# Attention value product in split float32r: operand buffers, their placement, and the handshakes between ScalarE, VectorE and TensorE

A Trainium2 kernel in raw Bass, reviewed for correctness before it was run.

## The reference

~~~python
import math
import jax, jax.numpy as jnp
from jax import lax
import numpy as np
D_MODEL = 2048
BATCH = 1
SEQ = 256
DEPTH = 1
SSM_GROUP = 16
SSM_WIDTH = D_MODEL // 2
SSM_GROUPS = SSM_WIDTH // SSM_GROUP
SSM_STATE = 64
DT_MIN = 0.001
DT_MAX = 0.1
N_HEADS = 16
QK_NOPE = 128
QK_ROPE = 64
V_HEAD = 128
Q_LORA = 512
KV_LORA = 512
ROPE_THETA = 10000.0
BLOCK_Q = 128
N_BRANCHES = 2
GATE_WIDTH = N_BRANCHES * D_MODEL
IN_WIDTH = SSM_WIDTH + Q_LORA + KV_LORA + QK_ROPE + GATE_WIDTH
D_FF = -(-8 * D_MODEL // (3 * 256)) * 256
DEEPNORM_ALPHA = (2.0 * DEPTH) ** 0.25
DEEPNORM_BETA = (8.0 * DEPTH) ** -0.25
LN_EPS = 1e-5
RMS_EPS = 1e-6
kernel_name = "hybrid_s5_mla_gated_deepnorm"
def layer_norm(x, g, b):
    x32 = x.astype(jnp.float32)
    mu = jnp.mean(x32, axis=-1, keepdims=True)
    var = jnp.mean(jnp.square(x32 - mu), axis=-1, keepdims=True)
    y = (x32 - mu) * lax.rsqrt(var + LN_EPS) * g.astype(jnp.float32) + b.astype(jnp.float32)
    return y.astype(x.dtype)
def rms_norm(x, g):
    x32 = x.astype(jnp.float32)
    y = x32 * lax.rsqrt(jnp.mean(jnp.square(x32), axis=-1, keepdims=True) + RMS_EPS)
    return (y * g.astype(jnp.float32)).astype(x.dtype)
def rope_tables(positions):
    inv_freq = 1.0 / (ROPE_THETA ** (jnp.arange(0, QK_ROPE, 2, dtype=jnp.float32) / QK_ROPE))
    ang = positions.astype(jnp.float32)[..., None] * inv_freq
    return jnp.cos(ang), jnp.sin(ang)
def apply_rope(t, cos, sin):
    t32 = t.astype(jnp.float32)
    t1, t2 = jnp.split(t32, 2, axis=-1)
    out = jnp.concatenate([t1 * cos - t2 * sin, t1 * sin + t2 * cos], axis=-1)
    return out.astype(t.dtype)
def s5_scan(u, lam_re, lam_im, log_dt, b_re, b_im, c_re, c_im, d_skip):
    f32 = jnp.float32
    bsz, seq, _ = u.shape
    u32 = u.astype(f32).reshape(bsz, seq, SSM_GROUPS, SSM_GROUP)
    lam_re = lam_re.astype(f32)
    lam_im = lam_im.astype(f32)
    dt = jnp.exp(log_dt.astype(f32))[:, None]
    mag = jnp.exp(lam_re * dt)
    ang = lam_im * dt
    abar_re = mag * jnp.cos(ang)
    abar_im = mag * jnp.sin(ang)
    den = jnp.square(lam_re) + jnp.square(lam_im)
    num_re = abar_re - 1.0
    coef_re = (num_re * lam_re + abar_im * lam_im) / den
    coef_im = (abar_im * lam_re - num_re * lam_im) / den
    b_re = b_re.astype(f32)
    b_im = b_im.astype(f32)
    bbar_re = coef_re[..., None] * b_re - coef_im[..., None] * b_im
    bbar_im = coef_re[..., None] * b_im + coef_im[..., None] * b_re
    bu_re = jnp.einsum('bsgp,gnp->bsgn', u32, bbar_re)
    bu_im = jnp.einsum('bsgp,gnp->bsgn', u32, bbar_im)
    a_re = jnp.broadcast_to(abar_re, bu_re.shape)
    a_im = jnp.broadcast_to(abar_im, bu_im.shape)
    def combine(left, right):
        ar1, ai1, br1, bi1 = left
        ar2, ai2, br2, bi2 = right
        ar = ar1 * ar2 - ai1 * ai2
        ai = ar1 * ai2 + ai1 * ar2
        br = ar2 * br1 - ai2 * bi1 + br2
        bi = ar2 * bi1 + ai2 * br1 + bi2
        return ar, ai, br, bi
    _, _, st_re, st_im = lax.associative_scan(combine, (a_re, a_im, bu_re, bu_im), axis=1)
    y = (jnp.einsum('bsgn,gpn->bsgp', st_re, c_re.astype(f32))
         - jnp.einsum('bsgn,gpn->bsgp', st_im, c_im.astype(f32))
         + d_skip.astype(f32) * u32)
    return y.reshape(bsz, seq, SSM_WIDTH).astype(u.dtype)
def mla_attention(q_nope, q_rope, k_nope, k_rope, v):
    bsz, seq = q_nope.shape[:2]
    n_blocks = seq // BLOCK_Q
    scale = 1.0 / math.sqrt(QK_NOPE + QK_ROPE)
    qn_b = q_nope.reshape(bsz, n_blocks, BLOCK_Q, N_HEADS, QK_NOPE).transpose(1, 0, 2, 3, 4)
    qr_b = q_rope.reshape(bsz, n_blocks, BLOCK_Q, N_HEADS, QK_ROPE).transpose(1, 0, 2, 3, 4)
    key_pos = jnp.arange(seq)
    def attend(args):
        blk, qn, qr = args
        s = (jnp.einsum('bqhd,bkhd->bhqk', qn, k_nope)
             + jnp.einsum('bqhr,bkr->bhqk', qr, k_rope)).astype(jnp.float32) * scale
        q_pos = blk * BLOCK_Q + jnp.arange(BLOCK_Q)
        mask = key_pos[None, :] <= q_pos[:, None]
        s = jnp.where(mask[None, None], s, -jnp.inf)
        p = jax.nn.softmax(s, axis=-1).astype(v.dtype)
        return jnp.einsum('bhqk,bkhd->bqhd', p, v)
    o = lax.map(attend, (jnp.arange(n_blocks), qn_b, qr_b))
    return o.transpose(1, 0, 2, 3, 4).reshape(bsz, seq, N_HEADS * V_HEAD)
def setup_inputs(seed: int = 0) -> dict:
    key = jax.random.key(seed)
    ks = jax.random.split(key, 26)
    f32 = jnp.float32
    L = DEPTH
    def nrm(k, shape, scale):
        return jax.random.normal(k, shape, f32) * scale
    x = jax.random.normal(ks[0], (BATCH, SEQ, D_MODEL), f32)
    offset = jax.random.randint(ks[1], (BATCH, 1), 0, 4096, dtype=jnp.int32)
    positions = offset + jnp.arange(SEQ, dtype=jnp.int32)[None, :]
    w_in = nrm(ks[2], (L, D_MODEL, IN_WIDTH), D_MODEL ** -0.5)
    ssm_lambda_re = -0.5 + nrm(ks[3], (L, SSM_GROUPS, SSM_STATE), 0.01)
    ssm_lambda_im = (math.pi * jnp.arange(SSM_STATE, dtype=f32))[None, None, :] + nrm(ks[4], (L, SSM_GROUPS, SSM_STATE), 0.01)
    ssm_log_dt = jax.random.uniform(ks[5], (L, SSM_GROUPS), f32, math.log(DT_MIN), math.log(DT_MAX))
    ssm_b_re = nrm(ks[6], (L, SSM_GROUPS, SSM_STATE, SSM_GROUP), (2.0 * SSM_GROUP) ** -0.5)
    ssm_b_im = nrm(ks[7], (L, SSM_GROUPS, SSM_STATE, SSM_GROUP), (2.0 * SSM_GROUP) ** -0.5)
    ssm_c_re = nrm(ks[8], (L, SSM_GROUPS, SSM_GROUP, SSM_STATE), (2.0 * SSM_STATE) ** -0.5)
    ssm_c_im = nrm(ks[9], (L, SSM_GROUPS, SSM_GROUP, SSM_STATE), (2.0 * SSM_STATE) ** -0.5)
    ssm_d = nrm(ks[10], (L, SSM_GROUPS, SSM_GROUP), 1.0)
    w_glu = nrm(ks[11], (L, SSM_WIDTH, 2 * D_MODEL), SSM_WIDTH ** -0.5)
    q_norm_g = 1.0 + nrm(ks[12], (L, Q_LORA), 0.02)
    w_uq = nrm(ks[13], (L, Q_LORA, N_HEADS * (QK_NOPE + QK_ROPE)), Q_LORA ** -0.5)
    kv_norm_g = 1.0 + nrm(ks[14], (L, KV_LORA), 0.02)
    w_ukv = nrm(ks[15], (L, KV_LORA, N_HEADS * (QK_NOPE + V_HEAD)), KV_LORA ** -0.5)
    w_out = nrm(ks[16], (L, D_MODEL, D_MODEL), DEEPNORM_BETA * D_MODEL ** -0.5)
    ln1_g = 1.0 + nrm(ks[17], (L, D_MODEL), 0.02)
    ln1_b = nrm(ks[18], (L, D_MODEL), 0.02)
    w_ffn_gate = nrm(ks[19], (L, D_MODEL, D_FF), D_MODEL ** -0.5)
    w_ffn_up = nrm(ks[20], (L, D_MODEL, D_FF), D_MODEL ** -0.5)
    w_ffn_down = nrm(ks[21], (L, D_FF, D_MODEL), DEEPNORM_BETA * D_FF ** -0.5)
    ln2_g = 1.0 + nrm(ks[22], (L, D_MODEL), 0.02)
    ln2_b = nrm(ks[23], (L, D_MODEL), 0.02)
    return {
        "x": x, "positions": positions, "w_in": w_in,
        "ssm_lambda_re": ssm_lambda_re, "ssm_lambda_im": ssm_lambda_im, "ssm_log_dt": ssm_log_dt,
        "ssm_b_re": ssm_b_re, "ssm_b_im": ssm_b_im, "ssm_c_re": ssm_c_re, "ssm_c_im": ssm_c_im,
        "ssm_d": ssm_d, "w_glu": w_glu,
        "q_norm_g": q_norm_g, "w_uq": w_uq, "kv_norm_g": kv_norm_g, "w_ukv": w_ukv,
        "w_out": w_out, "ln1_g": ln1_g, "ln1_b": ln1_b,
        "w_ffn_gate": w_ffn_gate, "w_ffn_up": w_ffn_up, "w_ffn_down": w_ffn_down,
        "ln2_g": ln2_g, "ln2_b": ln2_b,
    }
def reference(x, positions, w_in, ssm_lambda_re, ssm_lambda_im, ssm_log_dt, ssm_b_re, ssm_b_im,
              ssm_c_re, ssm_c_im, ssm_d, w_glu, q_norm_g, w_uq, kv_norm_g, w_ukv, w_out,
              ln1_g, ln1_b, w_ffn_gate, w_ffn_up, w_ffn_down, ln2_g, ln2_b):
    bsz, seq, _ = x.shape
    cos, sin = rope_tables(positions)
    cos_h, sin_h = cos[:, :, None, :], sin[:, :, None, :]
    split_at = [SSM_WIDTH, SSM_WIDTH + Q_LORA, SSM_WIDTH + Q_LORA + KV_LORA,
                SSM_WIDTH + Q_LORA + KV_LORA + QK_ROPE]
    h = x
    for l in range(DEPTH):
        z = h @ w_in[l]
        u_ssm, c_q, c_kv, k_rope_raw, gate_logits = jnp.split(z, split_at, axis=-1)
        y_ssm = s5_scan(u_ssm, ssm_lambda_re[l], ssm_lambda_im[l], ssm_log_dt[l], ssm_b_re[l],
                        ssm_b_im[l], ssm_c_re[l], ssm_c_im[l], ssm_d[l])
        glu_a, glu_b = jnp.split(jax.nn.gelu(y_ssm) @ w_glu[l], 2, axis=-1)
        ssm_out = glu_a * jax.nn.sigmoid(glu_b)
        q = (rms_norm(c_q, q_norm_g[l]) @ w_uq[l]).reshape(bsz, seq, N_HEADS, QK_NOPE + QK_ROPE)
        q_nope, q_rope = jnp.split(q, [QK_NOPE], axis=-1)
        q_rope = apply_rope(q_rope, cos_h, sin_h)
        kv = (rms_norm(c_kv, kv_norm_g[l]) @ w_ukv[l]).reshape(bsz, seq, N_HEADS, QK_NOPE + V_HEAD)
        k_nope, v = jnp.split(kv, [QK_NOPE], axis=-1)
        k_rope = apply_rope(k_rope_raw, cos, sin)
        mla_out = mla_attention(q_nope, q_rope, k_nope, k_rope, v)
        g_ssm, g_mla = jnp.split(jax.nn.sigmoid(gate_logits), 2, axis=-1)
        mix = (g_ssm * ssm_out + g_mla * mla_out) @ w_out[l]
        h = layer_norm(DEEPNORM_ALPHA * h + mix, ln1_g[l], ln1_b[l])
        ffn = (jax.nn.silu(h @ w_ffn_gate[l]) * (h @ w_ffn_up[l])) @ w_ffn_down[l]
        h = layer_norm(DEEPNORM_ALPHA * h + ffn, ln2_g[l], ln2_b[l])
    return h
_drawn_inputs = setup_inputs
def setup_inputs(seed=0):
    import zlib
    import numpy as np
    out = dict(_drawn_inputs(seed))
    spreads = {}
    factors = {'ssm_lambda_re': 64.0,
     'ssm_lambda_im': 64.0,
     'ssm_log_dt': 64.0,
     'ssm_b_re': 64.0,
     'ssm_b_im': 64.0,
     'ssm_c_re': 64.0,
     'ssm_c_im': 64.0,
     'q_norm_g': 8.0,
     'kv_norm_g': 8.0,
     'ln1_g': 2.712,
     'ln1_b': 2.727,
     'ln2_g': 7.985,
     'ln2_b': 8.155}
    for name, (base, spread) in spreads.items():
        noise = np.random.default_rng([zlib.crc32(name.encode()), seed]).standard_normal(out[name].shape)
        drawn = base * np.exp(spread * noise) if base else spread * noise
        out[name] = __import__('jax').numpy.asarray(drawn.astype(out[name].dtype))
    for name, factor in factors.items():
        out[name] = (out[name] * factor).astype(out[name].dtype)
    return out
~~~

## The kernel before

This version passed the check below.

Parts that the change does not touch are left out, as marked.

~~~python
from contextlib import ExitStack
import numpy as np
import concourse.bass as bass
from concourse import mybir
P = 128
TOK = 256
D = 2048
SSM_W, LORA, ROPE, HEADS = 1024, 512, 64, 16
GROUP, STATE = 16, 64
D_FF = 5632
ALPHA = 2.0 ** 0.25
LN_EPS, RMS_EPS = 1e-5, 1e-6
SM_SCALE = 1.0 / (192.0 ** 0.5)
KT = D // P
FT = D_FF // P
UT = SSM_W // P
CT = LORA // P
SLAB = 8 * P
RING = 4
HG = HEADS // 4
PAIRS = SSM_W // (2 * GROUP)
STEP = 4
HALF = STEP * GROUP
NC = TOK // STEP
PT = PAIRS // HG
FRONT0, FRONT_PER, FRONT_TURNS = 2, 4, 9
HEAD0 = FRONT_PER * FRONT_TURNS
HEAD_PER, HEAD_HOLE = 24, 5
GLU0 = HEAD0 + HEAD_PER * HG
GLU_PER = 4
OUT0 = GLU0 + GLU_PER * 8
OUT_PER = 8
EARLY = 4
FFN0 = OUT0 + OUT_PER * 4 - EARLY
FFN_PER, FFN_TURNS = 8, FT // 2
DOWN0 = FFN0 + FFN_PER * FFN_TURNS
DOWN_PER = 22
HEAD_REAL = HEAD_PER - 1
# ... lines 39 to 43 left out
C_ID, C_MASK, C_T, C_ONES, C_INVF, C_HALFPI, C_RMSEPS, C_LNEPS = 0, 128, 384, 640, 768, 769, 770, 771
C_N = 772
P_CG, P_D, P_G1, P_B1 = 0, 8, 16, 32
P_N = 48
FOLD_AT = 112
MAGIC = 12582912.0
TWO_PI = 6.283185
INV_2PI = 0.15915494309189535
PI_A, PI_B, PI_C = 6.28125, 1.93500518798828125e-3, 3.0199159819567e-07
NEG = -1.0e30
# ... lines 54 to 56 left out
ALU = mybir.AluOpType
ACT = mybir.ActivationFunctionType
DVE_HEAD = tuple(k for k in range(HEAD_PER) if k != HEAD_HOLE)
N_DVE = len(DVE_HEAD)
LO_HEAD = HEAD0
LO_GLU = LO_HEAD + HG * N_DVE
HEAD_TILES = 8
FREE0 = (8, 8)
GATHER_SP = 20
U_AT, Y_AT = (4, 6, 7, 8, 9), tuple(range(12, 23))
DVE_HEAD_STEPS = 62
DVE_GLU_STEPS = 2
DVE_OUT_STEPS = 2
# ... lines 70 to 83 left out
def build(nc, slabs, x, pos, consts, cols, ssm, ssm_b, ssm_c, ln_rows, out):
    with ExitStack() as ctx:
        def sem(name):
            return ctx.enter_context(nc.semaphore(name))
# ... lines 88 to 122 left out
        hT = folded_input("hT", a1, KT)
        a2 = a1 + 32800
        kmat = at("kmat", a2, [P, PT, HALF])
        tmp = at("tmp", a2, [P, 4, TOK])
        a3 = beyond(a2 + 4096, 0)
        act = at("act", a3, [P, FT, 2, TOK], F32R)
        o = a3
        mla = at("mla", o, [P, KT, TOK])
        xrow = at("xrow", o, [P, 2, D]); o += 16384
        gate = at("gate", o, [P, KT, TOK]); o += 16384
        ustage = at("ustage", a3 + 16384, [P, UT, STEP, NC])
        zT = at("zT", o, [P, 10, TOK])
        tmpB = at("tmpB", o, [P, 7, TOK])
        qT = at("qT", o, [P, 4, TOK])
        kT = at("kT", o + 4096, [P, 4, TOK]); o += 10240
        u4 = at("u4", o, [P, PAIRS, NC + 1]); o += PAIRS * (NC + 1) * 4
        d4 = at("d4", o, [P, 4, UT]); o += 128
        yb = at("yb", o, [P, UT, STEP, NC])
        wtmpB = at("wtmpB", o, [P, 4, (STEP - 1) * PT * GROUP])
        turn = at("turn", o, [P, 2, TOK])
        wb = at("wb", o, [P, PT, 2, STATE])
        power = at("power", o + 6144, [P, 2, 6, PAIRS]); o += 8192
        yT = folded_input("yT", beyond(o, FOLD_AT - 16), UT)
        ca = at("ca", o, [P, 2, PT, HALF + GROUP])
        wbase = at("wbase", o + 5120, [P, 2, PT, 2 * GROUP]); o += 8192
        bbar = at("bbar", o, [P, 2, PAIRS, GROUP]); o += 4096
        cP = at("cP", o, [P, PAIRS, 2, GROUP]); o += 4096 + 128
        prob = at("prob", o, [P, 384]); o += 1536
        probT = at("probT", o, [P, 384]); o += 1536
        ropecs = at("ropecs", o, [P, 2, TOK]); o += 2048
        sp = at("ssm_small", o, [P, 12, PAIRS]); o += 1536
        vT = at("vT", o, [P, 2, 4 * P]); o += 4096
        qr = at("qr", o, [P, 2, TOK]); o += 2048
        theta = at("theta", o, [P, PAIRS]); o += 4 * PAIRS
        assert o <= a3 + FT * 2 * TOK * 4 <= nc.sbuf_usable_end
        early = a3 + FT * TOK * 8 - 3 * EARLY * SLAB * 4
        eraw = at("eraw", early, [P, EARLY, SLAB])
        ehi = at("ehi", early + EARLY * SLAB * 4, [P, EARLY, SLAB], F32R)
        elo = at("elo", early + 2 * EARLY * SLAB * 4, [P, EARLY, SLAB], F32R)
        lnrow = at("lnrow", a1, [P, D], F32R)
        scol = at("scol", a2, [P, 2, P], F32R)
        srow = at("srow", a2 + 1024, [P, 2, P], F32R)
        rdiag = at("rdiag", a2 + 2048, [P, 2, P])
        stats1 = at("stats1", a2 + 3072, [P, 5, 6])
        bpar = at("bpar", a1, [P, 2, PAIRS, GROUP])
        bprod = at("bprod", a1 + 4096, [P, 4, PAIRS * GROUP])
        posi = at("posi", a2, [P, TOK], I32)
        ang = at("ang", a2 + 1024, [P, 3, TOK])
        squares = at("squares", half_way + 8192, [P, 8, TOK])
        sqsum = at("sqsum", a1 + 4096, [P, 2, TOK])
        rinv = at("rinv", a2, [P, 2, TOK])
        ps = ctx.enter_context(nc.psum_tensor("ps", [P, 8, 512], F32))
        GEMM, BU, YP, SC, TP, OP = 0, 2, 4, 5, 6, 7
        SCORE = (SC, YP, SC, BU + 1)
        H_BANK = (2, 3, 4, 5, 6, 7, 1, 0)
# ... lines 178 to 194 left out
        ssm_exp, ssm_phase, ssm_trig = sem("ssm_exp"), sem("ssm_phase"), sem("ssm_trig")
        rope_phase, rope_trig = sem("rope_phase"), sem("rope_trig")
        warm_ready, sq_sum = sem("warm_ready"), sem("sq_sum")
        sq_ready, ss_psum, rms_root, c_ready, c_hi, c_lo = (sem(n) for n in (
            "sq_ready", "ss_psum", "rms_root", "c_ready", "c_hi", "c_lo"))
        phase_ready, trig_ready, bu_psum, rotated, states_ready = (
            sem(n) for n in ("phase_ready", "trig_ready", "bu_psum", "rotated", "states_ready"))
        base_zero, u_zero, k_zero, in_u, in_d, in_y = (sem(n) for n in (
            "base_zero", "u_zero", "k_zero", "in_u", "in_d", "in_y"))
        last_u = sem("last_u")
        in_u_po, in_y_po = [sem(f"in_u_po{n}") for n in range(2)], sem("in_y_po")
        b_base, c_base, b_powers, c_powers, wt_psum, wb_ready, k_psum, k_ready, y_psum, y_ready = (sem(n) for n in (
            "b_base", "c_base", "b_powers", "c_powers", "wt_psum", "wb_ready", "k_psum", "k_ready", "y_psum", "y_ready"))
        qk_ready, scores, max_ready, exp_done, prob_ready, pt_psum, pt_copied = (
            sem(n) for n in ("qk_ready", "scores", "max_ready", "exp_done", "prob_ready",
                             "pt_psum", "pt_copied"))
        odd_parts = sem("odd_parts")
        o_psum, o_read, v_ready = sem("o_psum"), sem("o_read"), sem("v_ready")
        y_act, y_hi, y_lo = sem("y_act"), sem("y_hi"), sem("y_lo")
        glu_tanh, mix_sum, mix_hi, mix_lo = (sem(n) for n in (
            "glu_tanh", "mix_sum", "mix_hi", "mix_lo"))
        var_ready, root_ready, normed, h_psum, h_dve, h_act, h_hi, h_lo, h_rows = (sem(n) for n in (
            "var_ready", "root_ready", "normed", "h_psum", "h_dve", "h_act", "h_hi", "h_lo", "h_rows"))
        ffn_silu, ffn_prod, act_hi, act_lo, out_ready = (sem(n) for n in (
            "ffn_silu", "ffn_prod", "act_hi", "act_lo", "out_ready"))
        out_split, last_half = sem("out_split"), sem("last_half")
        lnrow_hi, lnrow_lo, split_done, s_ready, s_psum, s_copied, diag_ready, x_psum, out_act = (sem(n) for n in (
            "lnrow_hi", "lnrow_lo", "split_done", "s_ready", "s_psum", "s_copied", "diag_ready", "x_psum", "out_act"))
        def half_of(h):
            return slice(HALF * h, HALF * h + HALF)
        def by_parity(a):
            return a.rearrange("p (m a) k -> p m a k", a=2)
        def spread_piece(eng, b, q, g, done, m0=0, m1=UT):
            h = g ^ (q % 2)
            eng.dma_start(u4[HALF * h + GROUP * b:HALF * h + GROUP * b + GROUP, 4 * m0 + q:4 * m1:4, 1:NC + 1],
                          ustage[32 * q + GROUP * g:32 * q + GROUP * g + GROUP, m0:m1, b, :]).then_inc(done, 16)
        def gather_piece(eng, m0, m1, p, done):
# ... lines 232 to 238 left out
        def _(sy):
# ... lines 240 to 252 left out
            def load_half(n, s, h, done):
                cut = slice(h * 512, h * 512 + 512)
                sy.dma_start(raw[:, s:s + 1, cut], slabs[n:n + 1, :, cut].rearrange("a p n -> p a n")).then_inc(done, 16)
            def first_slab(n, s):
                sy.dma_start(raw[:, s:s + 1, :], slabs[n:n + 1].rearrange("a p n -> p a n")
# ... lines 258 to 415 left out
        def _(ac):
            st = Steps(ac, act_step)
            def high(i, start, per, k, hole=(), empty=0):
# ... lines 419 to 427 left out
                while (k + 1 + empty) % per in hole:
                    empty += 1
                nc.scalar.activation(whi[:, s, :], raw[:, s, :], ACT.Copy).then_inc(hi_ready, 1 + empty)
            def round_part(s, c0, c1):
                return nc.scalar.activation(whi[:, s, c0:c1], raw[:, s, c0:c1], ACT.Copy)
# ... lines 433 to 448 left out
            for k in range(8):
                ac.wait_ge(xt_psum, k + 1)
                nc.scalar.activation(xT[:, 2 * k:2 * k + 2, 0, :],
                                     ps[:, 2 + k % 6, :].rearrange("p (a t) -> p a t", a=2), ACT.Copy).then_inc(xt_hi, 1)
                if k in (1, 2, 3):
                    first_high(k - 1)
# ... lines 455 to 459 left out
            def front_copy(i, e, slot):
                ac.wait_ge(slab_used, FRONT0 + (3 + e if isinstance(i, int) and i == 0 else i * 4 + 2 * e + 2))
                nc.scalar.activation(zT[:, bass.ds(slot, 1), :], ps[:, e:e + 1, 0:TOK], ACT.Copy).then_inc(tile_free[e], 1)
            def u_copy(m):
                e = (m + 1) % 2
                ac.wait_ge(slab_used, FRONT0 + 2 * m + 20)
                nc.scalar.activation(ustage[:, m, :, :].rearrange("p j k -> p k j"),
                                     ps[:, e if m < UT - 1 else YP, 0:TOK].rearrange("p (k j) -> p k j", j=STEP), ACT.Copy
                                     ).then_inc(tile_free[e] if m < UT - 1 else last_u, 1)
            for e in range(2):
# ... lines 470 to 481 left out
            ac.wait_ge(ssm_phase, 2)
            nc.scalar.activation(sp[:, 5, :], theta[:, 0:PAIRS], ACT.Sin, scale=TWO_PI).then_inc(ssm_trig, 1)
            st(nc.scalar.activation(sp[:, 6, :], theta[:, 0:PAIRS], ACT.Abs))
            st.wait()
            nc.scalar.activation(sp[:, 6, :], sp[:, 6, :], ACT.Sin, scale=-TWO_PI,
# ... lines 487 to 519 left out
            for m in range(8):
                ac.wait_ge(c_ready, m + 1)
                nc.scalar.activation(cT[:, m, 0, :], zT[:, m, :], ACT.Copy).then_inc(c_hi, 1)
                if m == 3:
                    high(6, FRONT0, FRONT_PER, RING + 2)
# ... lines 525 to 550 left out
            def y_high(m):
                ac.wait_ge(y_act, 1 if m < UT - 2 else 2)
                ac.wait_ge(y_psum, HG)
                nc.scalar.activation(yT[:, m, 0, :].rearrange("p (k j) -> p j k", j=STEP), yb[:, m], ACT.Copy).then_inc(y_hi, 1)
            def head_turn(i, last=False):
                def hp(k):
                    high(i, HEAD0, HEAD_PER, k, (HEAD_HOLE,))
                def latent(k, to, h):
                    if h % 2 == 0:
                        ac.wait_ge(half_done, i * 6 + (k + h // 2 + 1))
                    else:
                        ac.wait_ge(slab_used, i * HEAD_PER + (HEAD0 + k + h // 2 + 1))
                    nc.scalar.activation(to[:, h, :], ps[:, h % 2, 0:TOK], ACT.Copy).then_inc(tile_free[h % 2], 1)
                def exps(h):
                    ac.wait_ge(max_ready, i * 4 + h + 1)
                    nc.scalar.activation(prob[:, 0:P], prob[:, 0:P], ACT.Exp, bias=sm[:, 2:3], scale=SM_SCALE,
                                         accum_out=sm[:, 4:5]).then_inc(exp_done, 1)
                    nc.scalar.activation(prob[:, P:384], prob[:, P:384], ACT.Exp, bias=sm[:, 3:4], scale=SM_SCALE,
                                         accum_out=sm[:, 5:6]).then_inc(exp_done, 1)
                def tanh_gate(g):
                    ac.wait_ge(slab_used, i * HEAD_PER + (HEAD0 + 10 + 2 * g))
                    if g == 4:
                        ac.wait_ge(in_u, 16 * 16)
                        ac.wait_ge(in_u_po[1], 16 * 16)
                    to = mla[:, bass.ds(i * 4 + g, 1), :] if g < 4 else gate[:, bass.ds(i * 4 + g - 4, 1), :]
                    nc.scalar.activation(to, ps[:, g % 2:g % 2 + 1, 0:TOK], ACT.Tanh, scale=0.5).then_inc(tile_free[g % 2], 1)
                def copy_pt(h):
                    ac.wait_ge(pt_psum, i * 4 + h + 1)
                    nc.scalar.activation(probT[:], ps[:, TP, 0:384], ACT.Copy).then_inc(pt_copied, 1)
                def base():
                    ac.wait_ge(y_ready, i + 1)
                    ac.wait_ge(base_zero, 1)
                    b_ = bbar[:, :, bass.ds(i * PT, PT), :]
                    nc.scalar.activation(wpad[:, :, 0:PT, HALF - GROUP:HALF], b_, ACT.Copy).then_inc(b_base, 1)
                    nc.scalar.activation(wpad[half_of(1), :, PT:PT + 1, HALF - GROUP:HALF],
                                         bbar[half_of(1), :, bass.ds(i * PT, 1), :], ACT.Copy).then_inc(b_base, 1)
                    nc.scalar.activation(wbase[:, :, :, 0:GROUP], b_, ACT.Copy).then_inc(b_base, 1)
                    nc.scalar.activation(ca[:, :, :, 0:GROUP].rearrange("p c n x -> p n c x"),
                                         cP[:, bass.ds(i * PT, PT), :, :], ACT.Copy).then_inc(c_base, 1)
                def weights_out(g):
                    ac.wait_ge(wt_psum, i * 2 + 2)
                    nc.scalar.activation(wb[:, :, g, :], ps[:, BU + g, :].rearrange("p (n s) -> p n s", n=PT), ACT.Copy
                                         ).then_inc(wb_ready, 1)
                def kernel_out():
                    ac.wait_ge(k_zero, 1)
                    ac.wait_ge(k_psum, i + 1)
                    for a in range(2):
                        for h in range(2):
                            from_ = ps[HALF * h:HALF * h + 32, (YP, SC)[a], 0:256].rearrange("p (m k) -> p m k", k=HALF)
                            for e in range(2):
                                nc.scalar.activation(by_parity(kmat[HALF * h + 32 * e:HALF * h + 32 * e + 32])[:, :, a, 32 * e:HALF],
                                                     from_[:, :, 0:HALF - 32 * e], ACT.Copy).then_inc(k_ready, 1)
                def values_out():
                    for t in range(2):
                        if t == 0:
                            ac.wait_ge(half_done, i * 6 + 6)
                        else:
                            ac.wait_ge(slab_used, i * HEAD_PER + HEAD0 + 8)
                        nc.scalar.activation(vT[:, t, :], ps[:, TP + t, :], ACT.Copy).then_inc(v_ready, 1)
                latent(0, qT, 0)
                latent(0, qT, 1)
                hp(4)
                latent(0, qT, 2)
                latent(0, qT, 3)
                base()
                latent(2, kT, 0)
                latent(2, kT, 1)
                hp(6)
                latent(2, kT, 2)
                latent(2, kT, 3)
                hp(7)
                weights_out(0)
                weights_out(1)
                kernel_out()
                hp(8)
                trig(i, 0)
                trig(i, 1)
# ... lines 628 to 654 left out
            def mix_high(kt, e):
                ac.wait_ge(mix_sum, kt + 1)
                nc.scalar.activation(mixT[:, bass.ds(kt, 1), 0, :], tmpB[:, 4 + e:5 + e, :], ACT.Copy, scale=0.5).then_inc(mix_hi, 1)
            def glu_turn(i, first):
                if not first:
# ... lines 660 to 666 left out
                gate_tanh(i, 1)
            glu_turn(0, True)
            with ac.Fori(1, 8) as i:
                glu_turn(i, False)
# ... lines 671 to 680 left out
            for k in range(RING):
                high(3, OUT0, OUT_PER, k + RING)
                ac.wait_ge(early_ready[k], 16)
                nc.scalar.activation(ehi[:, k, :], eraw[:, k, :], ACT.Copy).then_inc(early_hi, 1)
            first_root()
            norm_root(0, 1)
# ... lines 687 to 700 left out
            for k in range(KT):
                if k % 4 < 2:
                    ac.wait_ge(h_dve, k // 4 * 2 + k % 2 + 1)
                else:
                    ac.wait_ge(h_act, k // 4 * 2 + k % 2 + 1)
                nc.scalar.activation(hT[:, k, 0, :], tmp[:, k % 4, :], ACT.Copy).then_inc(h_hi, 1)
                if k % 4 < 2:
                    scale(k + 2)
            def ffn_turn(i, first):
                for e in range(2):
# ... lines 711 to 721 left out
                    ac.wait_ge(ffn_prod, i * 2 + e + 1)
                    nc.scalar.activation(act[:, bass.ds(i * 2 + e, 1), 0, :], tmp[:, 3:4, :], ACT.Copy).then_inc(act_hi, 1)
            ffn_turn(0, True)
            with ac.Fori(1, FFN_TURNS) as i:
                ffn_turn(i, False)
            ac.wait_ge(in_gb, 80)
            for k in range(4):
                high(0, DOWN0, 4, k + RING)
                half, cut = slice(64 * (k // 2), 64 * (k // 2) + 64), slice(1024 * (k % 2), 1024 * (k % 2) + 1024)
                ac.wait_ge(slab_used, DOWN0)
                nc.scalar.activation(lnrow[half, cut], gb[half, k // 2, cut], ACT.Copy).then_inc(lnrow_hi, 1)
            with ac.Fori(1, DOWN_PER - 1) as i:
                for k in range(4):
                    high(i, DOWN0, 4, k + RING)
            first_root()
            def s_copy(t, bank):
                ac.wait_ge(s_psum, t + 1)
                nc.scalar.activation(srow[:, t, :], ps[:, bank, 0:P], ACT.Copy).then_inc(s_copied, 1)
            def out_copy(t, n, bank, count):
                ac.wait_ge(x_psum, count)
                nc.scalar.activation(rows[:, t, n * 512:n * 512 + 512], ps[:, bank, :], ACT.Copy).then_inc(out_act, 1)
            norm_root(0, 3)
            s_copy(0, 7)
# ... lines 745 to 752 left out
        def _(pe):
# ... lines 754 to 831 left out
            pe.wait_ge(xt_lo, 8)
            fold_tile(0, 0, 4, xT, range(12, 16), False, True).then_inc(slab_used, 1)
            pe.wait_ge(lo_dve, FRONT0 + 4)
            fold_tile(1, 1, 0, xT, range(8, 16), False, True).then_inc(slab_used, 1)
            front_turn(1)
            with pe.Fori(2, 6) as i:
                front_turn(i)
            pe.wait_ge(in_cst, 16)
            for n in range(2):
                pe.wait_ge(sq_sum, n + 1)
                mm(ps[:, SC + n, 0:TOK], cst[:, C_ONES:C_ONES + P], sqsum[:, n, :], start=True, stop=True).then_inc(ss_psum, 1)
            with pe.Fori(6, FRONT_TURNS - 1) as i:
                front_turn(i)
# ... lines 845 to 847 left out
            for i in range(HG):
                def evicted(b, n):
                    pe.wait_ge(tile_free[b], i * HEAD_TILES + (FREE0[b] + n))
                def latent_tiles(k, n0, n_tiles, src0, extra=0):
                    head_low(i, k)
                    for b in range(n_tiles):
                        evicted(b % 2, n0 + b // 2)
                        ins = fold_tile(b % 2, k % RING, CT * b, cT, range(src0, src0 + CT), True, True)
                        if b < n_tiles - 1:
                            ins.then_inc(half_done, 1)
# ... lines 858 to 873 left out
                def kernels():
# ... lines 875 to 880 left out
                    for m in range(PT // 2):
                        for first, cols_, n_cols in ((0, 0, GROUP), (1, GROUP, 3 * GROUP)):
                            for c in range(2):
                                for a in range(2):
                                    n = 2 * m + a
                                    for g in range(2):
                                        h = g ^ a
                                        weight = wpad[half_of(g), c, n, HALF - 32:HALF] if first else wbase[half_of(g), c, n, :]
                                        ins = mm(ps[HALF * h:HALF * h + 32, (YP, SC)[a], m * HALF + cols_:m * HALF + cols_ + n_cols],
                                                 weight, ca[half_of(g), c, n, 0:n_cols], start=(c == 0), stop=(c == 1))
                    ins.then_inc(k_psum, 1)
                def b_product():
# ... lines 893 to 895 left out
                    for m in range(PT // 2):
                        for c in range(2):
                            for a, g in ((0, 0), (0, 1), (1, 0), (1, 1)):
                                h = g ^ a
                                slot = (m - (1 if a == 0 and g == 1 else 0)) % (PT // 2)
                                ins = mm(ps[half_of(g), BU + a, c * 256 + m * NC:c * 256 + (m + 1) * NC],
                                         wb[half_of(h), c * 4 + slot, g, :], u4[half_of(h), i * PT + 2 * m + a, 0:NC],
                                         start=True, stop=True)
                    ins.then_inc(bu_psum, 1)
                def kernel_part(m, a, start):
                    n = 2 * m + a
                    for h in range(2):
                        ins = mm(ps[half_of(h), (BU, YP)[a], m * NC:(m + 1) * NC], kmat[half_of(h), n, :],
                                 u4[half_of(h), i * PT + n, 1:NC + 1], start=start, stop=False)
                    return ins
# ... lines 911 to 915 left out
                def y_product():
                    pe.wait_ge(odd_parts, i + 1)
                    pe.wait_ge(states_ready, i * 2 + 2)
                    def state_part(m, a, c):
                        n = 2 * m + a
                        for g in range(2):
                            ins = mm(ps[half_of(g ^ a), (BU, YP)[a], m * NC:(m + 1) * NC], ca[half_of(g), c, n, GROUP:GROUP + HALF],
                                     prod[half_of(g), 2 * c + 1, n * NC:(n + 1) * NC], start=False,
                                     stop=(c == 1 and (a == 0 or m == PT // 2 - 1)))
                        return ins
                    for m in range(PT // 2):
                        kernel_part(m, 0, True)
                        for c in range(2):
                            state_part(m, 0, c)
# ... lines 930 to 932 left out
                def rotated_part(h, q, c0, n, start, stop):
                    return mm(ps[:, SCORE[h], c0:c0 + n], qr[half_of(h % 2), h // 2, q * P:(q + 1) * P],
                              zT[half_of(h % 2), 8 + h % 2, 0:n], start=start, stop=stop)
                def plain_part(h, q, c0, n, start, stop):
                    return mm(ps[:, SCORE[h], c0:c0 + n], qT[:, h, q * P:(q + 1) * P], kT[:, h, 0:n], start=start, stop=stop)
                def first_scores():
                    for b in range(2):
# ... lines 940 to 945 left out
                    for h in range(2):
                        for q, c0, n in score_blocks:
                            ins = plain_part(h, q, c0, n, False, q == 1)
                        ins.then_inc(scores, 1)
                def second_plain():
                    pe.wait_ge(max_ready, i * 4 + 1)
                    pe.wait_ge(rotated, i + 2)
                    for h in range(2, 4):
                        for q, c0, n in score_blocks:
                            plain_part(h, q, c0, n, q == 0, False)
                def second_rotated():
                    for q, c0, n in score_blocks:
                        for h in range(2, 4):
                            ins = rotated_part(h, q, c0, n, False, q == 1)
                            if q == 1:
                                ins.then_inc(scores, 1)
                def turn_probs(h):
                    if h == 0:
                        pe.wait_ge(v_ready, i * 2 + 1)
                    pe.wait_ge(prob_ready, i * 4 + h + 1)
                    nc.tensor.transpose(ps[:, TP, 0:P], prob[:, 0:P], ident)
                    nc.tensor.transpose(ps[:, TP, P:2 * P], prob[:, P:2 * P], ident)
                    nc.tensor.transpose(ps[:, TP, 2 * P:3 * P], prob[:, 2 * P:3 * P], ident).then_inc(pt_psum, 1)
                def values(h):
                    pe.wait_ge(pt_copied, i * 4 + h + 1)
                    if h == 0:
                        pe.wait_ge(v_ready, i * 2 + 2)
                    pe.wait_ge(o_read, i * 4 + h + 1)
                    mm(ps[:, OP, 0:TOK], vT[:, 0, h * P:(h + 1) * P], probT[:, 0:TOK], start=True, stop=False)
                    mm(ps[:, OP, P:TOK], vT[:, 1, h * P:(h + 1) * P], probT[:, TOK:384], start=False,
                       stop=True).then_inc(o_psum, 1)
                def gate_half(n):
                    g, h = n // 2, n % 2
                    if h == 0:
                        evicted(g % 2, 4 + g // 2)
                    if n == 0:
                        pe.wait_ge(rope_read, i + 1)
                    head_low(i, 8 + n)
                    ins = fold_tile(g % 2, (8 + n) % RING, 0, xT, range(8 * h, 8 * h + 8), h == 0, h == 1)
                    ins.then_inc(slab_used, 1)
                pe.wait_ge(c_lo, 8)
                latent_tiles(0, 0, 2, 0)
                latent_tiles(1, 1, 2, 0)
                latent_tiles(2, 2, 2, CT)
                latent_tiles(3, 3, 2, CT)
                latent_tiles(4, 4, 2, 0, extra=1)
                weight_turns()
                kernels()
                pe.wait_ge(o_read, i * 4 + 1)
                for h in range(2):
                    head_low(i, 6 + h)
                    for t in range(2):
                        ins = row_tile(TP + t, (6 + h) % RING, t, cT, range(CT + 2 * h, CT + 2 * h + 2), h == 0, h == 1)
                        if h == 1 and t == 0:
                            ins.then_inc(half_done, 1)
# ... lines 1001 to 1024 left out
            def glu_tile(i, e):
                late_low(i * GLU_PER + (GLU0 + e))
                fold_tile(e, e, 0, yT, range(UT), True, True).then_inc(slab_used, 1)
            pe.wait_ge(y_ready, HG + 1)
            pe.wait_ge(max_ready, HG * 4)
# ... lines 1030 to 1178 left out
        def _(ve):
            st = Steps(ve, dve_step)
            V = nc.vector
# ... lines 1182 to 1219 left out
            def s5_angle():
# ... lines 1221 to 1225 left out
                st(V.tensor_scalar(w[1], w[1], MAGIC, None, ALU.subtract)); st.wait()
                V.tensor_tensor(theta[:, 0:PAIRS], w[0], w[1], ALU.subtract).then_inc(ssm_phase, 1)
                st(V.tensor_tensor(w[2], re, re, ALU.mult))
                st(V.tensor_tensor(w[3], im, im, ALU.mult)); st.wait()
# ... lines 1230 to 1246 left out
            def s5_powers():
# ... lines 1248 to 1263 left out
                for n in (0, 4):
                    st(V.tensor_tensor(power[:, 0, n, :], t[0], t[1], ALU.subtract))
                    st(V.tensor_tensor(power[:, 1, n, :], t[2], t[3], ALU.add))
                st(V.tensor_scalar(theta[:], theta[:], float(STEP), None, ALU.mult)); st.wait()
                st(V.tensor_tensor(t[0], bR, bR, ALU.mult))
                st(V.tensor_tensor(t[1], bI, bI, ALU.mult))
                st(V.tensor_tensor(t[2], bR, bI, ALU.mult))
                st(V.tensor_scalar(t[3], theta[:], MAGIC, None, ALU.add)); st.wait()
                st(V.tensor_tensor(power[:, 0, 5, :], t[0], t[1], ALU.subtract))
                st(V.tensor_scalar(power[:, 1, 5, :], t[2], 2.0, None, ALU.mult))
# ... lines 1274 to 1352 left out
            with ve.Fori(0, HG) as i:
# ... lines 1354 to 1388 left out
                def phases():
                    ve.wait_ge(c_powers, i * 2 + 2)
                    turns = theta[:, bass.ds(i * PT, PT)].rearrange("p (n o) -> p n o", o=1).to_broadcast([P, PT, NC])
                    times = tvals[:, 0:NC].rearrange("p (o k) -> p o k", o=1).to_broadcast([P, PT, NC])
                    st(V.tensor_tensor(cosT[:], times, turns, ALU.mult)); st.wait()
# ... lines 1394 to 1412 left out
                def recur(n0, n1):
                    if n0 == 0:
                        st.wait()
                    for n in range(n0, n1):
                        a_ = sp[:, 3, bass.ds(i * PT + n, 1)].to_broadcast([P, NC])
                        part = slice(n * NC, (n + 1) * NC)
                        for c in range(2):
                            st(V.tensor_tensor_scan(prod[:, 2 * c + 1, part], a_, prod[:, 2 * c, part], 0.0, ALU.mult, ALU.add))
# ... lines 1421 to 1455 left out
                    ve.wait_ge(slab_used, i * HEAD_PER + (HEAD0 + 5))
                    st.wait()
                    same, cross = of_tiles(states[:, 0]), of_tiles(states[:, 1])
                    st(V.tensor_tensor(same, ps[:, 0:2, 0:TOK], ropecs[:], ALU.mult))
                    st(V.tensor_tensor(cross[:, 0, :], ps[:, 0, 0:TOK], sinr, ALU.mult))
                    V.tensor_tensor(cross[:, 1, :], ps[:, 1, 0:TOK], cosr, ALU.mult).then_inc(rope_read, 1)
                def rotate_sums():
                    same, cross = of_tiles(states[:, 0]), of_tiles(states[:, 1])
                    st.wait()
                    ve.wait_ge(rope_read, i + 1)
                    for h in range(4):
                        r, to = slice(32 * h, 32 * h + 32), 64 * (h % 2)
                        st(V.tensor_tensor(qr[to:to + 32, h // 2, :], same[r, 0, :], same[r, 1, :], ALU.subtract))
                        ins = V.tensor_tensor(qr[to + 32:to + 64, h // 2, :], cross[r, 0, :], cross[r, 1, :], ALU.add)
                        if h < 3:
                            st(ins)
                        else:
                            ins.then_inc(qk_ready, 1)
                def head_out(h):
                    ve.wait_ge(o_psum, i * 4 + h + 1)
                    ve.wait_ge(tile_free[h % 2], i * HEAD_TILES + (FREE0[h % 2] + 5 + h // 2))
                    g_ = mla[:, bass.ds(i * 4 + h, 1), :].rearrange("p a t -> p (a t)")
                    V.scalar_tensor_tensor(g_, g_, 1.0, ps[:, OP, 0:TOK], ALU.add, ALU.mult).then_inc(o_read, 1)
                head_low(i, 2)
                b_mult()
                b_sums()
                head_low(i, 3)
                c_mult()
                c_sums()
                head_low(i, 4)
                phases()
                head_low(i, 6)
                rotate()
                head_low(i, 7)
                rotate_sums()
                head_low(i, 8)
                head_low(i, 9)
                softmax_max(0)
                head_low(i, 10)
                turn_back()
                normalise(0)
                head_low(i, 11)
                head_low(i, 12)
                combine()
                recur(0, PT // 2)
                softmax_max(1)
                head_low(i, 13)
                head_low(i, 14)
                normalise(1)
                recur(PT // 2, PT)
                head_low(i, 15)
                head_out(0)
                turn_forward()
                head_low(i, 16)
                softmax_max(2)
                y_out()
                normalise(2)
                head_low(i, 17)
                head_out(1)
                head_low(i, 18)
                head_low(i, 19)
                softmax_max(3)
                head_low(i, 20)
                normalise(3)
                head_out(2)
                head_low(i, 21)
                head_low(i, 22)
                head_out(3)
                head_low(i, 23)
                head_low(i, 24)
                head_low(i, 25)
            st.leave(HG, DVE_HEAD_STEPS)
            for m in range(UT):
                ve.wait_ge(y_hi, m + 1)
                V.tensor_tensor(yT[:, m, 1, :].rearrange("p (k j) -> p j k", j=STEP), yb[:, m],
                                yT[:, m, 0, :].rearrange("p (k j) -> p j k", j=STEP).bitcast(F32), ALU.subtract).then_inc(y_lo, 1)
            def mix(kt, e):
                ve.wait_ge(glu_tanh, kt + 1)
                V.scalar_tensor_tensor(tmpB[:, 2, :], tmpB[:, e, :], 1.0, ps[:, 2 * e, 0:TOK], ALU.add, ALU.mult
                                       ).then_inc(glu_a_read, 1)
                ve.wait_ge(glu_a_read, kt + 1)
                st(V.scalar_tensor_tensor(tmpB[:, 3:4, :], gate[:, bass.ds(kt, 1), :], 1.0, tmpB[:, 2:3, :],
                                          ALU.add, ALU.mult)); st.wait()
                V.scalar_tensor_tensor(tmpB[:, 4 + e:5 + e, :], tmpB[:, 3:4, :], 0.5, mla[:, bass.ds(kt, 1), :],
                                       ALU.mult, ALU.add).then_inc(mix_sum, 1)
            def mix_low(kt, e):
# ... lines 1542 to 1560 left out
            st.enter(0, 1)
            glu_turn(0, True)
            st.leave(1, 1)
            with ve.Fori(1, 8) as i:
# ... lines 1565 to 1673 left out
            def h_row(c):
                cut = bass.ds(c * 256, 256)
                r_ = rows[:, :, cut]
                V.tensor_tensor(r_, r_, gb[:, 0:1, cut].to_broadcast([P, 2, 256]), ALU.mult).then_inc(h_rows, 1)
                ve.wait_ge(h_rows, c * 2 + 1)
                V.tensor_tensor(r_, r_, gb[:, 1:2, cut].to_broadcast([P, 2, 256]), ALU.add).then_inc(h_rows, 1)
            ffn_turn(0, True)
            ve.wait_ge(in_gb, 64)
# ... lines 1682 to 1798 left out
def shape_constants():
# ... lines 1800 to 1805 left out
    c[:, C_INVF] = np.tile(inv, 4)
# ... lines 1807 to 1810 left out
def kernel(**inputs):
# ... lines 1812 to 1834 left out
    for name, v in arrays.items():
        v = np.ascontiguousarray(v)
        given[name] = v
        args.append(nc.dram_tensor(name, v.shape, mybir.dt.from_np(v.dtype), kind="ExternalInput").ap())
    out = nc.dram_tensor("out", (TOK, D), F32, kind="ExternalOutput").ap()
# ... lines 1840 to 1843 left out
~~~

## The change

The change moves most of the probability-times-value product from plain float32 to float32r, using the hi/lo split that the kernel already applies to its dense products. ScalarE writes the rounded high parts of the first value tile and of the transposed probabilities, and VectorE subtracts them from PSUM to get the low parts. TensorE then sums hi·hi, hi·lo and lo·hi, while the small second key block stays in float32. To make room, `theta` moves into spare bytes behind `wbase`, `probT` takes the folded alignment right after `yT`, and `vlo` goes into the gap behind `kmat`.

~~~diff
--- before.py
+++ after.py
@@ -146,15 +146,19 @@
         ca = at("ca", o, [P, 2, PT, HALF + GROUP])
         wbase = at("wbase", o + 5120, [P, 2, PT, 2 * GROUP]); o += 8192
         bbar = at("bbar", o, [P, 2, PAIRS, GROUP]); o += 4096
         cP = at("cP", o, [P, PAIRS, 2, GROUP]); o += 4096 + 128
+        theta = at("theta", o - 128 - 4096 - 4096 - 1024, [P, PAIRS])
+        o -= 32
+        probT = at("probT", o, [P, 4 + 2 * TOK], F32R)[:, 4:].rearrange("p (a t) -> p a t", a=2); o += 16 + 2048 + 16
         prob = at("prob", o, [P, 384]); o += 1536
-        probT = at("probT", o, [P, 384]); o += 1536
+        probT1 = at("probT1", o, [P, P]); o += 512 + 128
         ropecs = at("ropecs", o, [P, 2, TOK]); o += 2048
         sp = at("ssm_small", o, [P, 12, PAIRS]); o += 1536
-        vT = at("vT", o, [P, 2, 4 * P]); o += 4096
+        vhi = at("vhi", o, [P, 4 * P], F32R); o += 2048
+        v1 = at("v1", o, [P, 4 * P]); o += 2048
         qr = at("qr", o, [P, 2, TOK]); o += 2048
-        theta = at("theta", o, [P, PAIRS]); o += 4 * PAIRS
+        vlo = at("vlo", a2 + 2176, [P, 4 * P], F32R)
         assert o <= a3 + FT * 2 * TOK * 4 <= nc.sbuf_usable_end
         early = a3 + FT * TOK * 8 - 3 * EARLY * SLAB * 4
         eraw = at("eraw", early, [P, EARLY, SLAB])
         ehi = at("ehi", early + EARLY * SLAB * 4, [P, EARLY, SLAB], F32R)
@@ -209,8 +213,9 @@
             sem(n) for n in ("qk_ready", "scores", "max_ready", "exp_done", "prob_ready",
                              "pt_psum", "pt_copied"))
         odd_parts = sem("odd_parts")
         o_psum, o_read, v_ready = sem("o_psum"), sem("o_read"), sem("v_ready")
+        v_low, pt_low = sem("v_low"), sem("pt_low")
         y_act, y_hi, y_lo = sem("y_act"), sem("y_hi"), sem("y_lo")
         glu_tanh, mix_sum, mix_hi, mix_lo = (sem(n) for n in (
             "glu_tanh", "mix_sum", "mix_hi", "mix_lo"))
         var_ready, root_ready, normed, h_psum, h_dve, h_act, h_hi, h_lo, h_rows = (sem(n) for n in (
@@ -575,9 +580,10 @@
                     to = mla[:, bass.ds(i * 4 + g, 1), :] if g < 4 else gate[:, bass.ds(i * 4 + g - 4, 1), :]
                     nc.scalar.activation(to, ps[:, g % 2:g % 2 + 1, 0:TOK], ACT.Tanh, scale=0.5).then_inc(tile_free[g % 2], 1)
                 def copy_pt(h):
                     ac.wait_ge(pt_psum, i * 4 + h + 1)
-                    nc.scalar.activation(probT[:], ps[:, TP, 0:384], ACT.Copy).then_inc(pt_copied, 1)
+                    nc.scalar.activation(probT[:, 0, :], ps[:, TP, 0:TOK], ACT.Copy).then_inc(pt_copied, 1)
+                    nc.scalar.activation(probT1[:], ps[:, TP, TOK:384], ACT.Copy).then_inc(pt_copied, 1)
                 def base():
                     ac.wait_ge(y_ready, i + 1)
                     ac.wait_ge(base_zero, 1)
                     b_ = bbar[:, :, bass.ds(i * PT, PT), :]
@@ -605,9 +611,9 @@
                         if t == 0:
                             ac.wait_ge(half_done, i * 6 + 6)
                         else:
                             ac.wait_ge(slab_used, i * HEAD_PER + HEAD0 + 8)
-                        nc.scalar.activation(vT[:, t, :], ps[:, TP + t, :], ACT.Copy).then_inc(v_ready, 1)
+                        nc.scalar.activation((vhi, v1)[t][:], ps[:, TP + t, :], ACT.Copy).then_inc(v_ready, 1)
                 latent(0, qT, 0)
                 latent(0, qT, 1)
                 hp(4)
                 latent(0, qT, 2)
@@ -960,21 +966,24 @@
                             if q == 1:
                                 ins.then_inc(scores, 1)
                 def turn_probs(h):
                     if h == 0:
-                        pe.wait_ge(v_ready, i * 2 + 1)
+                        pe.wait_ge(v_low, i + 1)
                     pe.wait_ge(prob_ready, i * 4 + h + 1)
                     nc.tensor.transpose(ps[:, TP, 0:P], prob[:, 0:P], ident)
                     nc.tensor.transpose(ps[:, TP, P:2 * P], prob[:, P:2 * P], ident)
                     nc.tensor.transpose(ps[:, TP, 2 * P:3 * P], prob[:, 2 * P:3 * P], ident).then_inc(pt_psum, 1)
                 def values(h):
-                    pe.wait_ge(pt_copied, i * 4 + h + 1)
+                    cut = slice(h * P, h * P + P)
+                    pe.wait_ge(pt_copied, i * 8 + 2 * h + 2)
+                    pe.wait_ge(pt_low, i * 4 + h + 1)
                     if h == 0:
                         pe.wait_ge(v_ready, i * 2 + 2)
                     pe.wait_ge(o_read, i * 4 + h + 1)
-                    mm(ps[:, OP, 0:TOK], vT[:, 0, h * P:(h + 1) * P], probT[:, 0:TOK], start=True, stop=False)
-                    mm(ps[:, OP, P:TOK], vT[:, 1, h * P:(h + 1) * P], probT[:, TOK:384], start=False,
-                       stop=True).then_inc(o_psum, 1)
+                    mm(ps[:, OP, 0:TOK], vhi[:, cut], probT[:, 0, :], start=True, stop=False)
+                    mm(ps[:, OP, 0:TOK], vhi[:, cut], probT[:, 1, :], start=False, stop=False)
+                    mm(ps[:, OP, 0:TOK], vlo[:, cut], probT[:, 0, :], start=False, stop=False)
+                    mm(ps[:, OP, P:TOK], v1[:, cut], probT1[:], start=False, stop=True).then_inc(o_psum, 1)
                 def gate_half(n):
                     g, h = n // 2, n % 2
                     if h == 0:
                         evicted(g % 2, 4 + g // 2)
@@ -1470,8 +1479,15 @@
                         if h < 3:
                             st(ins)
                         else:
                             ins.then_inc(qk_ready, 1)
+                def values_low():
+                    ve.wait_ge(v_ready, i * 2 + 1)
+                    V.tensor_tensor(vlo[:], ps[:, TP, :], vhi[:].bitcast(F32), ALU.subtract).then_inc(v_low, 1)
+                def turned_low(h):
+                    ve.wait_ge(pt_copied, i * 8 + 2 * h + 2)
+                    V.tensor_tensor(probT[:, 1, :], ps[:, TP, 0:TOK], probT[:, 0, :].bitcast(F32), ALU.subtract
+                                    ).then_inc(pt_low, 1)
                 def head_out(h):
                     ve.wait_ge(o_psum, i * 4 + h + 1)
                     ve.wait_ge(tile_free[h % 2], i * HEAD_TILES + (FREE0[h % 2] + 5 + h // 2))
                     g_ = mla[:, bass.ds(i * 4 + h, 1), :].rearrange("p a t -> p (a t)")
@@ -1489,22 +1505,25 @@
                 head_low(i, 7)
                 rotate_sums()
                 head_low(i, 8)
                 head_low(i, 9)
+                values_low()
                 softmax_max(0)
                 head_low(i, 10)
                 turn_back()
                 normalise(0)
                 head_low(i, 11)
                 head_low(i, 12)
+                turned_low(0)
                 combine()
                 recur(0, PT // 2)
                 softmax_max(1)
                 head_low(i, 13)
                 head_low(i, 14)
                 normalise(1)
                 recur(PT // 2, PT)
                 head_low(i, 15)
+                turned_low(1)
                 head_out(0)
                 turn_forward()
                 head_low(i, 16)
                 softmax_max(2)
@@ -1514,13 +1533,15 @@
                 head_out(1)
                 head_low(i, 18)
                 head_low(i, 19)
                 softmax_max(3)
+                turned_low(2)
                 head_low(i, 20)
                 normalise(3)
                 head_out(2)
                 head_low(i, 21)
                 head_low(i, 22)
+                turned_low(3)
                 head_out(3)
                 head_low(i, 23)
                 head_low(i, 24)
                 head_low(i, 25)
~~~

## The check

The check is the build for the chip, then a run in the instruction-level simulator with its race detector on. The run must end, and the outputs must be finite and agree with the reference within bounds. The ways it can end:

A. it passes
B. a data race: two accesses to the same memory (SBUF, PSUM or DRAM) that nothing orders, a PSUM bank conflict among them
C. a semaphore race: a wait that different increments can meet, or an increment or clear that is not ordered with a wait and can change what the wait sees
D. deadlock or hang: instructions wait on each other for ever, whether the build finds the cycle, the simulator stops, or the run times out
E. NaN or inf turns up in an output or on the way
F. wrong values: finite, but they differ from the reference by more than the check allows
G. a read of memory that was never written or still holds another tile's data, or an access out of bounds
H. the build refuses the kernel: no space, an operand or instruction that the hardware rules do not allow, or a check of the builder such as low-precision accumulation
I. the chip stops the program with an error

## The review, before the run

**Space after a3.** `ca` starts at a3+59648, `wbase` ends at 66816, and `bbar` starts at 67840.
- `theta` lands at 76160-128-4096-4096-1024 = 66816, which is in the 1024 spare bytes.
- `yT` lies over it later. `y_high` waits `y_psum` HG, which follows `states_ready`, which follows the last `phases()`. That is ordered.
- With `yT` starting 96 bytes past `ca`, its data is 59760..76144. After `o -= 32`, `probT` starts at 76128 and its data at 76144. The data areas touch but do not overlap; only pads do.
- The rest ends at exactly 90112 = FT*2*TOK*4, so the assert holds.

**`vlo` at a2+2176..a2+4224.** The assert does not cover this buffer. It would overwrite `mla[:, 0, 0:32]` if a3 were a2+4096.
- `beyond` is not shown. If it aligns to 256, a1 ≡ 96, a2 = a1+32800 ≡ 128, and a3 = a2+4224, so the fit is exact.
- The 128-byte pad after `probT1` brings `vhi` and `v1` to 0 mod 256, which supports that modulus.
- `kmat` ends at a2+2048. `ang` is used earlier; `tmp`, `rdiag` and `stats1` are used later.

**TP bank.** TensorE writes the value tile, ScalarE copies it to `vhi`, and VectorE reads it in `values_low`. `turn_probs(0)` now waits `v_low` i+1, and `v_low` itself follows `v_ready` i*2+1, so both readers are done. `turned_low(h)` waits `pt_copied` i*8+2h+2, so both ScalarE copies have left the bank before VectorE enters it. Every `turned_low(h)` precedes `normalise(h+1)` on VectorE, and `values(h)` waits `pt_low`, so the next transposes cannot overwrite the bank early. The PSUM page of the Trainium skill counts read against read in one bank and quadrant as a collision; the full count of two rules that out.

**SBUF reuse.**
- `vlo` and `vhi` are rewritten only after `head_out(3)` has waited `o_psum`. For `vhi` the chain continues through `o_read` and `half_done`.
- For `probT` and `probT1`, `copy_pt(h+1)` waits `pt_psum`. That chain already protected the old `probT` from `values(h)`.
- `turned_low(h+1)` waits on the same copy, so the low half is protected as well.

**Counts.** `pt_copied` gains 8 per turn against i*8+2h+2. `pt_low` gains 4 against i*4+h+1, and `v_low` gains 1 against i+1. `v_ready` is unchanged at 2. The new VectorE instructions do not go through `st`, so `DVE_HEAD_STEPS` = 62 stays right. A hidden `pt_copied` wait on the old scale would break this, but none appears in the shown code.

**Deadlock.** The ScalarE and TensorE orders are partly hidden.
- `values_low` sits before `softmax_max(0)`, so `values_out` must precede `exps(0)`. Its row tiles use slabs 6 and 7, whose low parts are ready by `head_low(i, 7)`, and it is the natural next evacuation.
- `turned_low(0)` needs `copy_pt(0)` before `exps(1)`, which is the natural order because the probability buffer is single.
- `turned_low(1)` before `head_out(0)` needs `turn_probs(1)` not to sit behind `y_product`. `normalise(1)` is finished well before `turn_forward`, so that is likely.
- `turned_low(2)` follows `softmax_max(3)`, and `turned_low(3)` sits directly before `head_out(3)`. Neither adds a meaningful constraint.

**Layout and numerics.** Transposed columns 0:256 are keys 0..127 for both query blocks; 256:384 are keys 128..255 for block 1. Products over 0:TOK and P:TOK match that. The first matmul starts all 256 columns, and the later ones add into them. Operand types pair up as F32R with F32R and F32 with F32. Only lo·lo is dropped, as in an ordinary hi/lo split. The `bitcast(F32)` subtraction into an F32R output is the form used for `yT`. Every new buffer is fully written before it is read.

**Least trust:** the address of `vlo`, then the place of `turned_low(1)` in VectorE's order.

A 0.80, B 0.05, C 0.01, D 0.07, E 0.01, F 0.03, G 0.01, H 0.02, I 0.00
Forecast: A

## The result

The version passed the check.

## An earlier try

An earlier version of this change failed with a data race:

~~~text
PsumBankConflict: PSUM bank conflict (core 0): DVE READ(ps) and the earlier Activation READ(ps) both use PSUM bank 6, partitions 0-31, and nothing orders them: the earlier instruction is Activation instruction #133 and engine DVE is only synchronized with Activation instructions through #132. Two engines may not access one 2048-byte PSUM bank within the same 32-partition quadrant at the same time, reads included and whether or not their bytes overlap (here partitions 0-127 on Activation and 0-127 on DVE): the bank is one single-ported RAM per partition and the hardware does not arbitrate. On trn2 the NEFF runs to completion and NRT reports TRAINIUM_NC_ERROR_TYPE_PSUM_COLLISION (NRT_EXEC_COMPLETED_WITH_ERR, code 1004), a colliding read can return corrupted data and a colliding Activation or DVE write is mostly dropped; measured for every pairing of a PE write, an Activation read or write and a DVE read or write in one block, clean across quadrants and across banks. Order the two with a semaphore wait, or put them on different banks. (neuron-cc's scheduler fences such pairs, in a pass concourse does not run; Tile serializes the accesses to each PSUM bank.)
[cut]
~~~

From that version to this one:

~~~diff
--- before.py
+++ after.py
@@ -1478,19 +1478,19 @@
                         ins = V.tensor_tensor(qr[to + 32:to + 64, h // 2, :], cross[r, 0, :], cross[r, 1, :], ALU.add)
                         if h < 3:
                             st(ins)
                         else:
                             ins.then_inc(qk_ready, 1)
                 def values_low():
                     ve.wait_ge(v_ready, i * 2 + 1)
                     V.tensor_tensor(vlo[:], ps[:, TP, :], vhi[:].bitcast(F32), ALU.subtract).then_inc(v_low, 1)
                 def turned_low(h):
-                    ve.wait_ge(pt_copied, i * 8 + 2 * h + 1)
+                    ve.wait_ge(pt_copied, i * 8 + 2 * h + 2)
                     V.tensor_tensor(probT[:, 1, :], ps[:, TP, 0:TOK], probT[:, 0, :].bitcast(F32), ALU.subtract
                                     ).then_inc(pt_low, 1)
                 def head_out(h):
                     ve.wait_ge(o_psum, i * 4 + h + 1)
                     ve.wait_ge(tile_free[h % 2], i * HEAD_TILES + (FREE0[h % 2] + 5 + h // 2))
                     g_ = mla[:, bass.ds(i * 4 + h, 1), :].rearrange("p a t -> p (a t)")
                     V.scalar_tensor_tensor(g_, g_, 1.0, ps[:, OP, 0:TOK], ALU.add, ALU.mult).then_inc(o_read, 1)
                 head_low(i, 2)
                 b_mult()
~~~

## Why

The risk in this change is bank `TP` = 6, because three engines now use it in each head. TensorE transposes into it. ScalarE copies it out in two instructions, into `probT[:, 0, :]` and `probT1[:]`. VectorE then reads it again in `turned_low` to form the low part.

**The wait in `turned_low`.** `copy_pt` raises `pt_copied` by two per head, so by eight per trip. With `ve.wait_ge(pt_copied, i * 8 + 2 * h + 2)` the levels in trip 0 are 2, 4, 6 and 8, and the last level of trip 3 is 32. Each level means that both copies of that head are complete, so ScalarE has left the bank.

The earlier try waited for `i * 8 + 2 * h + 1`. That covers the data VectorE needs: columns `0:TOK` and the finished high part. It leaves the second copy, of columns `TOK:384` of the same bank, free to run beside VectorE's read. The tool reported "DVE READ(ps) and the earlier Activation READ(ps) both use PSUM bank 6", with VectorE synchronised through #132 and the conflict at #133. That wait is the only difference shown between the two versions, so the pair of runs decides this point. That #132 and #133 are the two copies is the natural reading; the message does not name them.

**Why the same `+ 1` is right in `values_low`.** It waits `v_ready, i * 2 + 1`. The second value copy reads `ps[:, TP + t, :]` with t = 1, which is bank 7. Only the first copy reads bank 6, so one increment is enough. This wait is the same in the failing and the passing version.

**The next writer of bank 6.** `turn_probs(0)` waits `v_low, i + 1`. This puts the transposes after VectorE's read of the value tile, and it also puts `values(0)` after the write of `vlo`. Later, for h from 0 to 2, each `turned_low(h)` stands before `normalise(h + 1)` in VectorE's order, and `values(h)` waits `pt_low, i * 4 + h + 1`. In the next trip TensorE waits `o_read, i * 4 + 1` before its value tiles. Dropping one of these waits was not run.

**Operand buffers.** `head_out(3)` waits for `o_psum` before the next trip's `values_low` rewrites `vlo`. `turned_low(h + 1)` is held by the copy that follows the next head's transposes; this guards `probT` from `values(h)` if `values(h)` stands before those transposes in TensorE's order, which is left out above.

**Space.** `theta` takes a3+66816..66944 behind `wbase`. The data of `yT` ends at 76144, where the data of `probT` begins, and the total comes to exactly 90112. `vlo` ends at a2+4224, 128 bytes past `tmp`, and stays clear of `mla` only if `beyond` rounds a3 up that far. An overlap would let `values_low` in trips 1 to 3 overwrite `mla` row 0, which trip 0 filled. The pass speaks against that.

**Numerics.** The three float32r products cover hi·hi, hi·lo and lo·hi. The second key block stays in float32 and adds into columns `P:TOK`, after a start that covers all of `0:TOK`.

**Not settled.** The evidence does not show how much slack the bounds leave after lo·lo is dropped. `beyond` and part of the engine order are left out above, so the `vlo` address and the absence of a cycle rest on the pass rather than on a full reading.

## On a chip

The tool's message says that unordered reads of one bank and quadrant by ScalarE and VectorE were measured to collide on trn2, so the ordering in the passing version matters there as well. Nothing shown establishes that the chip rounds float32r operands as the simulator does, so the accuracy of the split product on silicon stays open.

## The review in hindsight

The forecast of A was right. The deciding step was the bank account of `turned_low`: the review read the wait as the full count of two, so that "both ScalarE copies have left the bank before VectorE enters it", and tied this to the rule that two reads in one bank and quadrant collide. That is the fault of the earlier try, one increment away.

The count list backed this up with eight increments of `pt_copied` per trip. The address sums also hold: `theta` in the spare bytes, `yT` and `probT` touching at 76144, and 90112 as the exact end.

One gap is small. The review did not say why `values_low` may stop at the first increment of `v_ready` while `turned_low` may not. The answer is in `ps[:, TP + t, :]`: the second value copy reads bank 7. Stating that would have closed the most similar-looking wait.

## What to carry to other kernels

When one evacuation of a PSUM bank is split into two instructions and another engine also reads that bank in the same 32-partition quadrant, check that the other engine's read is ordered against each of these instructions on the bank, and not just behind the one that produces its data. The Trainium skill's PSUM page counts read against read by two engines at once in one bank and quadrant as a collision, whatever the columns. After such a split, rescale every wait on the semaphore, and check each partial count by asking which bank the remaining instructions still touch.
